# A change to a kernel

A Trainium2 kernel in raw Bass. Each change is traced through the code before it is run; then its result is given, and at the end why.

## The inputs

From the reference program:

~~~python
D_MODEL = 1024
BATCH = 1
SEQ = 256
DEPTH = 1
DEC_BATCH = 8
DEC_SEQ = 1
PAST_LEN = 1024
PAGE_SIZE = 128
HEAD_DIM = 64
D_ATTN = D_MODEL // 2
N_HEADS = D_ATTN // HEAD_DIM
N_KV_HEADS = N_HEADS // 4
GROUP = N_HEADS // N_KV_HEADS
WINDOW = 128
ATTN_BLOCK = 128
ROT_DIM = HEAD_DIM // 4
ROPE_THETA = 500000.0
D_RNN = D_MODEL - D_ATTN
N_RNN_BLOCKS = 8
RNN_BLOCK_W = D_RNN // N_RNN_BLOCKS
CONV_WIDTH = 4
LRU_C = 8.0
D_MIX = D_ATTN + D_RNN
KV_W = N_KV_HEADS * HEAD_DIM
D_IN = D_ATTN + 2 * KV_W + 2 * D_RNN
N_EXPERTS = 32
TOP_K = 4
D_FF_EXPERT = D_MODEL
SWIGLU_LIMIT = 7.0
SWIGLU_ALPHA = 1.702
MOE_BLOCK = 128
EPS = 1e-6
kernel_name = "hymba_swa_sink_rglru_moe_step"
~~~

The reference program's inputs, by name, type and shape:

~~~text
x_prompt: float32 [1, 256, 1024]
x_sample: float32 [8, 1, 1024]
cache_k: float32 [1, 8, 128, 2, 64]
cache_v: float32 [1, 8, 128, 2, 64]
state_conv: float32 [1, 8, 3, 512]
state_h: float32 [1, 8, 512]
g_mix_norm: float32 [1, 1024]
w_in: float32 [1, 1024, 1792]
g_q_norm: float32 [1, 64]
g_k_norm: float32 [1, 64]
attn_sinks: float32 [1, 8]
conv_w: float32 [1, 4, 512]
conv_b: float32 [1, 512]
w_lru_a: float32 [1, 8, 64, 64]
b_lru_a: float32 [1, 8, 64]
w_lru_x: float32 [1, 8, 64, 64]
b_lru_x: float32 [1, 8, 64]
lru_lambda: float32 [1, 512]
g_attn_out: float32 [1, 512]
g_rnn_out: float32 [1, 512]
w_out: float32 [1, 1024, 1024]
g_ffn_norm: float32 [1, 1024]
w_router: float32 [1, 1024, 32]
b_router: float32 [1, 32]
w_gate_up: float32 [1, 32, 1024, 2048]
b_gate_up: float32 [1, 32, 2048]
w_down: float32 [1, 32, 1024, 1024]
b_down: float32 [1, 32, 1024]
~~~

## The kernel

This version passes the check below. Parts that the changes do not touch are left out, as marked.

~~~python
from contextlib import ExitStack
import concourse.bass as bass
from concourse import mybir
F32 = mybir.dt.float32
I32 = mybir.dt.int32
U32 = mybir.dt.uint32
ALU = mybir.AluOpType
ACT = mybir.ActivationFunctionType
AX = mybir.AxisListType.X
P = 128
D = 1024
KT = D // P
# ... lines 13 to 15 left out
NT = 3
# ... lines 17 to 19 left out
HD = 64
NC = 4
DG = 512
E = 32
# ... lines 24 to 26 left out
CAP = 64
N_OVER = 16
ITEMS = E + N_OVER
PIECES = 6
GU = 4
SLOTS = 10
PIECE = 4 * FF
POS0 = 4096
EPS = 1e-6
SCALE = HD ** -0.5
LRU_C = 8.0
LIMIT = 7.0
ALPHA = 1.702
PAIRS = E // 2
ADDS = 8
EARLY = 1
BIAS = 12
ROUND = 5
PLACE = ((6, 7), (4, 5))
# ... lines 46 to 52 stand in the diff
R_CONV, R_H0, R_CW, R_CB, R_BA, R_BX, R_LAM, R_GR, R_GA, N_VROWS = 0, 24, 32, 36, 37, 38, 39, 40, 41, 42
def hybrid_layer(nc, a, o):
    ctx = ExitStack()
    with ctx:
        def sb(name, shape, dt=F32):
            return ctx.enter_context(nc.sbuf_tensor(name, shape, dt))
        def sem(name):
            return ctx.enter_context(nc.semaphore(name))
        EXTRA = 12222
        mem = sb("mem", [P, SLOTS * PIECE + EXTRA])
        ovi = sb("ovi", [1, 1 + N_OVER], I32)
        slot = [mem[:, PIECE * s:PIECE * s + PIECE] for s in range(SLOTS)]
        def beyond(n0, n):
            return mem[:, SLOTS * PIECE + n0:SLOTS * PIECE + n0 + n]
        small = beyond(64, 64)
        smx = beyond(128, 64).rearrange("p (a b) -> p a b", a=4)
        sink_p = beyond(202, 8)
        sink_s = beyond(210, 1)[0:64, :]
        gm = beyond(212, KT)
        gateT = beyond(0, T)[0:E, :]
        x_row = beyond(264, NT * D).rearrange("p (i n) -> p i n", i=NT)
        xg = x_row[:, 2, :]
        xq = beyond(3336, D // 4)
# ... lines 76 to 81 left out
        def cc(name, p0=0, p1=P):
            return beyond(*coff[name])[p0:p1, :]
        ident = cc("ident")
# ... lines 85 to 88 left out
        yT = beyond(3948, NC * T).rearrange("p (c t) -> p c t", c=NC)
        qk = beyond(5004, 5 * T).rearrange("p (c t) -> p c t", c=5)
        xc = beyond(6324, NC * T).rearrange("p (c t) -> p c t", c=NC)
        yg = xc
        xe = beyond(7380, NC * (3 + NP_)).rearrange("p (c t) -> p c t", c=NC)
        bd = beyond(8928, 8 * P).rearrange("p (a c n) -> p a c n", a=2, c=NC)
        kv_new = beyond(10916, 3 * P).rearrange("p (b n) -> p b n", b=3)
        vT = beyond(11300, T)
        wr = beyond(11564, KT * E).rearrange("p (k e) -> p k e", k=KT)
        brt = beyond(11820, E)
        qbd = beyond(11852, NS * 8).rearrange("p (b h) -> p b h", b=NS)
        vecg = beyond(11948, NC * N_VROWS + 10)
        vec = vecg[:, 0:NC * N_VROWS].rearrange("p (c r) -> p c r", c=NC)
        vg = vecg[:, NC * N_VROWS:]
        xs, ctmp, osum = (beyond(12126 + 32 * j, 32).rearrange("p (c b) -> p c b", c=NC) for j in range(3))
        ps = ctx.enter_context(nc.psum_tensor("ps", [P, 8, 512], F32))
# ... lines 105 to 115 left out
        xn_row = beyond(3948, 2 * WIDE).rearrange("p (i n) -> p i n", i=2)
        xnq = beyond(3948 + 2 * WIDE, D // 4 + 3)
        idxg = beyond(6264, 3)
        gft = beyond(6268, KT)
        g_sb = beyond(6324, DG)
        up_sb = beyond(6836, DG)
        act_sb = up_sb
        gated = beyond(7348, T)
        place_cols = beyond(7612, NT * ITEMS).rearrange("p (i m) -> p i m", i=NT)
        gate_cols = beyond(7756, NT * ITEMS).rearrange("p (i m) -> p i m", i=NT)
        chosen = beyond(7612, 2 * NT * ITEMS)
        xT_t = beyond(7900, KT * P)
        xT = xT_t.rearrange("p (k t) -> p k t", k=KT)
        bdf = beyond(8928, 8 * P)
        oh = bdf[:, 0:384]
        oht = bdf[:, 384:768]
        rt = bdf[:, 768:1024]
# ... lines 133 to 139 stand in the diff
        actT = g_sb.rearrange("p (j t) -> p j t", j=4)
        actT_first = xg[:, DG:D].rearrange("p (j t) -> p j t", j=4)
        LAST_PAIR = [(odd, j) for odd in range(2) for j in range(GU)] + [(odd, GU + h) for odd in range(2) for h in range(2)]
        w_out = [slot[3 - half].rearrange("p (c n) -> p c n", c=NC) for half in range(2)]
        scr = mem[:, 4 * PIECE:6 * PIECE]
        diag_x = [scr[:, P * i:P * i + P] for i in range(NT)]
        v0 = scr[0:KT, 384:512]
        ones_t = scr[:, 2200:2328]
        rb = scr[:, 2400:2400 + T]
        st10 = scr[0:10, 1400:1400 + T]
# ... lines 150 to 163 left out
        s_dT = scr[0:NS, 6408:6472]
        s_dg = scr[0:64, 6472:6480]
        st0 = scr[0:3, 6480:6992]
        st1 = x_row[0:NS, 2, 0:512]
        st2 = x_row[0:9, 2, 512:1024]
        rs_a, rs_r = smx[:, 0, 0:NT], smx[:, 1, 0:NT]
        s_id = sem("ident_and_gmix_landed")
        s_con, s_vrow, s_kc, s_vc, s_bd, s_misc, s_wout, s_gf = map(
            sem, ("const_landed", "vrows_landed", "kcache_landed", "vcache_landed",
                  "gatew_landed", "misc_landed", "wout_landed", "gffn_landed"))
# ... lines 174 to 180 stand in the diff
        names = ("ss_x", "ms_x", "rstd_x", "diag", "rb_mm", "rb_cp", "sum_o", "ht_tr", "ht_cp", "proj", "proj_cp", "y_cp", "gelu", "kc_tr", "kc_cp", "v_ev", "v_tr", "v_cp", "sqqk", "msqk", "ivqk", "rsqk", "qn", "rotd", "sin",
                 "bcd", "roped", "conv", "lam_in", "lamexp", "sp", "gate", "gate_s", "av", "u2", "us", "rnn", "mixed",
                 "sq_o", "ms_o", "iv_o", "rs_o",
                 "scores", "masked", "neg_m", "exps", "pn", "p_tr", "p_cp", "p_cp2", "pv", "o_cp", "qbd_r",
                 "sc_t", "sc_cp", "sc_tr", "s_rd", "s_neg", "s_exp", "s_pn", "s_ptr", "s_pcp", "s_pv",
                 "kr_tr", "krow_cp", "st_tr", "st_cp", "out_a", "xmid_a", "out_r", "xq_in", "xq", "xq_tr",
                 "xq_cp", "xmid", "wr_g", "xn1", "ss_f", "ms_f", "rstd_f",
                 "xnt_tr", "xnt_cp", "xnt_cp2", "logit", "topd", "tope", "mask", "posd", "ovd", "gt_tr", "gt_cp")
        S = {n: sem(n) for n in names}
        s_kout, s_tok, s_bdn, s_hout, s_cout, s_wout_r = map(sem, ("kv_stored", "tokens_landed", "down_bias_landed", "h_stored",
                                                             "conv_stored", "wout_rnn_landed"))
        m_used, m_gu, m_g, m_sig, m_act, m_atr, m_aT, m_ysb, m_xg, m_xT = map(
            sem, ("slot_used", "gateup_done", "g_done", "sigmoid_done", "act_done", "act_transposed", "actT_copied",
                  "y_copied", "rows_gathered", "xT_copied"))
        m_xr, m_xtr = map(sem, ("rows_copied", "rows_transposed"))
        m_idx, m_gated, m_oh, m_pl, m_add, m_up, s_out = map(
            sem, ("slots_known", "gates_placed", "pair_chosen",
                  "results_placed", "results_added", "up_done", "outputs_stored"))
# ... lines 199 to 205 stand in the diff
        XBANK = (4, 6)
        block = ctx.enter_context(nc.Block())
        def counter():
            n = {}
            def up(s, k=1):
                n[s.name] = n.get(s.name, 0) + k
                return n[s.name]
            return up
        @block.sync
        def _(sp):
# ... lines 216 to 220 left out
            sp.dma_start(ident, a["const"][:, 0:P]).then_inc(s_id, 16)
# ... lines 222 to 240 left out
            for j in range(1, len(CONST_GROUPS)):
                n0 = sum(GROUP_WIDTH[:j])
                sp.dma_start(beyond(con_at[j], GROUP_WIDTH[j]), a["const"][:, n0:n0 + GROUP_WIDTH[j]]).then_inc(s_con, 16)
            def load_piece(s, e, j):
                if j < GU:
                    src = w_gu[bass.ds(e * D + j * 2 * P, 2 * P), :].rearrange("(p t) n -> p t n", t=2)
                    sp.dma_start(slot[s].rearrange("p (t n) -> p t n", t=2), src).then_inc(s_slot[s], 16)
                else:
                    src = w_dn[bass.ds(e * FF + (j - GU) * 4 * P, 4 * P), :].rearrange("(p t) n -> p t n", t=4)
                    sp.dma_start(slot[s].rearrange("p (t n) -> p t n", t=4), src).then_inc(s_slot[s], 16)
            def load_first(i):
                load_piece(i, i // PIECES, i % PIECES)
# ... lines 253 to 256 left out
            sp.dma_start(w_out[1], a["w_out"][0, DG:D, :].rearrange("(c p) n -> p c n", p=P)).then_inc(s_wout_r, 16)
# ... lines 258 to 260 left out
            load_first(6)
            load_first(7)
            sp.wait_ge(S["pv"], 2)
            sp.wait_ge(S["ms_o"], 1)
            load_first(4)
            sp.wait_ge(S["s_pv"], 1)
            sp.wait_ge(s_cout, 32)
            load_first(5)
            sp.wait_ge(S["out_a"], 5)
            load_first(3)
# ... lines 271 to 279 stand in the diff
            sp.wait_ge(S["out_r"], 5)
            load_first(2)
            sp.wait_ge(S["logit"], NT)
            load_first(9)
            turn = ROUND * 2 * PIECES
            with sp.Fori(0, 2) as u:
                for n in range(turn):
                    x, j = divmod(SLOTS + n, PIECES)
                    sp.wait_ge(m_used, u * turn + (n + 1))
                    load_piece(n % SLOTS, u * (2 * ROUND) + x, j)
            sp.wait_ge(S["ovd"], 1)
            sp.dma_start(bias_dn, a["b_down"][0]).then_inc(s_bdn, 16)
            for i in range(2 * turn + SLOTS, (E - 2) * PIECES):
                sp.wait_ge(m_used, i - SLOTS + 1)
                load_piece(i % SLOTS, i // PIECES, i % PIECES)
            for i, (odd, j) in enumerate(LAST_PAIR, (E - 2) * PIECES):
                sp.wait_ge(m_used, i - SLOTS + 1)
                if i < E * PIECES - 1:
                    load_piece(i % SLOTS, E - 2 + odd, j)
                else:
                    src = w_dn[E * FF - 4 * P:E * FF, :].rearrange("(p t) n -> p t n", t=4)
                    dst = slot[i % SLOTS].rearrange("p (t n) -> p t n", t=4)
                    sp.dma_start(dst[:, 0:2, :], src[:, 0:2, :]).then_inc(s_slot[i % SLOTS], 16)
                    sp.dma_start(dst[:, 2:4, :], src[:, 2:4, :]).then_inc(s_last, 16)
            n_over = sp.value_load(ovi[0:1, 0:1], min_val=0, max_val=N_OVER // 2)
            with sp.If(n_over > 0):
                with sp.Fori(0, n_over) as m:
                    sp.wait_ge(m_used, m * (2 * PIECES) + E * PIECES)
                    for odd in range(2):
                        e = sp.value_load(ovi[0:1, bass.ds(m * 2 + 1 + odd, 1)], min_val=0, max_val=E - 1)
                        for j in range(PIECES):
                            again, s = divmod(PIECES * odd + j, SLOTS)
                            if again:
                                sp.wait_ge(m_used, m * (2 * PIECES) + (E * PIECES + s + 1))
                            load_piece(s, e, j)
            yp = o["y_prompt"][0]
            done = (PAIRS - 1) * ADDS
            sp.wait_ge(m_add, ADDS * n_over + (done + 4))
            sp.sem_inc(sp_passed, 1)
# ... lines 319 to 321 left out
            for i in range(2):
                for h in range(2):
                    sp.wait_ge(m_add, ADDS * n_over + (done + 5 + 2 * i + h))
                    sp.sem_inc(sp_passed, 1)
# ... lines 326 to 332 left out
        def _(pool):
# ... lines 334 to 351 left out
            pool.dma_start(brt[:, :], a["b_router"].to_broadcast([P, E])).then_inc(s_misc, 16)
            pool.dma_start(sink_p[:, :], a["attn_sinks"].to_broadcast([P, 8])).then_inc(s_misc, 16)
# ... lines 354 to 374 left out
            def per_channel(r):
                return vec[:, :, r:r + 1].to_broadcast([P, NC, NS])
            pool.wait_ge(s_misc, 16 * 11)
            pool.wait_ge(S["ht_cp"], 9)
            then(pool.tensor_tensor(wr[:, :, :], wr[:, :, :], vg[:, 2:2 + KT, None].to_broadcast([P, KT, E]), ALU.mult),
# ... lines 380 to 400 left out
            def sum_squares(n, sq, sqs):
# ... lines 402 to 404 left out
                then(pool.tensor_copy(sqs.rearrange("p (j s) -> p j s", s=NS),
                                      sq[:, 0, None, NP_:T].to_broadcast([P, P // NS, NS])), "sum_o")
# ... lines 407 to 414 left out
        def _(act):
# ... lines 416 to 434 left out
            for k in range(NT):
# ... lines 436 to 581 left out
            def copy_x(g, half):
                act.wait_ge(m_xtr, 2 * g + (half + 1))
                for j in range(4):
                    kt = 4 * half + j
                    act.activation(xT[:, kt, :], ps[:, XBANK[half], P * j:P * j + P], ACT.Copy,
                                   scale=gft[:, kt:kt + 1]).then_inc(m_xT, 1)
            def sigmoid(q, odd):
                act.wait_ge(m_g, q + 1)
                act.activation(sig_sb[odd], g_sb, ACT.Sigmoid, scale=ALPHA).then_inc(m_sig, 1)
            def copy_act(q, dst=actT):
# ... lines 592 to 608 stand in the diff
                copy_act(p * 2 + 1)
                if ahead:
                    copy_x(p + 1, 0)
                    copy_x(p + 1, 1)
            act.wait_ge(s_hout, 32)
            act.wait_ge(s_cout, 32)
            copy_rows(0, 0)
            copy_rows(0, 1)
            act.wait_ge(s_gf, 16)
            copy_x(0, 0)
            copy_x(0, 1)
# ... lines 620 to 626 stand in the diff
            copy_act(E - 2, actT_first)
            sigmoid(E - 1, 1)
            copy_act(E - 1)
            act.wait_ge(m_used, PIECES * E)
# ... lines 631 to 644 stand in the diff
            def then(ins, name=None):
                s = S[name] if name else s_dve
                n = up(s)
                ins.then_inc(s, 1)
                dve.wait_ge(s, n)
            def inv(dst, src, scale):
                then(dve.tensor_scalar(dst, src, scale, EPS, ALU.mult, ALU.add))
            def mean_x(k):
                i = SEQ[k]
                dve.wait_ge(S["ss_x"], k + 1)
# ... lines 655 to 657 left out
            def diag(k):
# ... lines 659 to 661 left out
                then(dve.tensor_scalar(diag_x[i][r, 0:ROWS[i]], ident[r, 0:ROWS[i]], small[r, 8 + i:9 + i], None,
# ... lines 663 to 694 left out
            cosb = cc("cos")[:, None, :].to_broadcast([P, 5, T])
            sinb = cc("sin")[:, None, :].to_broadcast([P, 5, T])
# ... lines 697 to 709 left out
            maskb = cc("mask")[:, None, :].to_broadcast([P, 8, 256])
# ... lines 711 to 726 left out
            def over_sums(n, pt, w_):
# ... lines 728 to 731 left out
                then(dve.tensor_tensor(pt[:, :, :], pt[:, :, :], sums[:, :, None].to_broadcast([P, 8, w_]), ALU.mult),
# ... lines 733 to 748 left out
            then(dve.tensor_scalar(small[:, 28:32], acc, -LRU_C / 2, None, ALU.mult), "sp")
            dve.wait_ge(S["sc_tr"], 1)
            then(dve.tensor_tensor(s_dg[:, :], ps[0:64, 6, 64:72], cc("diag", 0, 64), ALU.mult))
# ... lines 752 to 766 left out
            then(dve.tensor_scalar(s_dg[:, :], cc("diag", 0, 64), s_sb[:, 128:129], None, ALU.mult), "s_pn")
# ... lines 768 to 772 left out
            def attn_gain(n):
                return vec[:, :, R_GA:R_GA + 1].to_broadcast([P, NC, n])
# ... lines 775 to 823 left out
            inverse(rs_a, ps[:, 1, 0:NT], "iv_o")
# ... lines 825 to 831 left out
            inverse(rs_r, ps[:, 1, 8:8 + NT], "iv_o")
# ... lines 833 to 856 left out
            lg = rt[:, 64:160].rearrange("p (i e) -> p i e", i=NT)
            mx8 = rt[:, 0:24].rearrange("p (i k) -> p i k", i=NT)
            ix8 = rt[:, 24:48].bitcast(U32).rearrange("p (i k) -> p i k", i=NT)
            ex = rt[:, 48:60].rearrange("p (i k) -> p i k", i=NT)
            ixf, gt = (rt[:, 160 + 12 * j:172 + 12 * j].rearrange("p (i k) -> p i k", i=NT) for j in range(2))
            sm = rt[:, 220:223]
            msk = oht[:, 0:96].rearrange("p (i e) -> p i e", i=NT)
            ohv = oh.rearrange("p (i k e) -> p i k e", i=NT, k=TK)
            def top4(k):
# ... lines 866 to 871 left out
                then(dve.tensor_tensor(ex[:, i, :], mx8[:, i, 0:4], mx8[:, i, 0:1].to_broadcast([P, TK]),
# ... lines 873 to 875 left out
                then(dve.tensor_tensor(ohv[:, i], cc("iota")[:, None, :].to_broadcast([P, TK, E]),
                                       ixf[:, i, :, None].to_broadcast([P, TK, E]), ALU.is_equal))
                if i == 2:
                    then(dve.tensor_scalar(ohv[:, i], ohv[:, i], cc("valid"), None, ALU.mult))
                then(dve.tensor_reduce(msk[:, i, :], ohv[:, i].rearrange("p k e -> p e k"), AX, ALU.add), "mask")
            def gates(k):
# ... lines 882 to 886 left out
                then(dve.tensor_tensor(ohv[:, i], ohv[:, i], gt[:, i, :, None].to_broadcast([P, TK, E]), ALU.mult))
                then(dve.tensor_reduce(gate_cols[:, i, 0:E], ohv[:, i].rearrange("p k e -> p e k"), AX, ALU.add))
            def places(k):
# ... lines 890 to 894 left out
                dve.tensor_tensor(oneh[:, i, :].rearrange("p (a s) -> p a s", a=2),
                                  cc("slot")[:, None, :].to_broadcast([P, 2, CAP]),
                                  place_cols[:, i, 0:2, None].to_broadcast([P, 2, CAP]),
# ... lines 898 to 910 left out
            top4(0)
            copy_q()
            top4(1)
            mean_f(2)
            places(0)
            places(1)
            top4(2)
            places(2)
            for k in range(NT):
                gates(k)
            then(dve.tensor_copy(xn_row[:, :, D], cc("tok")[:, 0:2]))
            then(dve.tensor_copy(xnq[:, D // 4:D // 4 + 1], cc("tok")[:, 2:3]))
            put_gates(slice(0, 2))
            slotb = cc("slot")[:, None, None, :].to_broadcast([P, NT, 2, CAP])
            def choose(g):
                dve.tensor_tensor(oneh.rearrange("p i (a s) -> p i a s", a=2), slotb,
                                  place_cols[:, :, bass.ds(g * 2, 2)][:, :, :, None].to_broadcast([P, NT, 2, CAP]),
                                  ALU.is_equal).then_inc(m_oh, 1)
                put_gates(bass.ds(g * 2, 2))
            cnt, ext, incl, excl = rt[:, 64:96], rt[:, 96:128], rt[:, 128:160], oh[:, 0:E]
            dve.wait_ge(S["posd"], NT + 1)
            then(dve.tensor_copy(cnt, ps[:, 3, 0:E]))
            exps, nth = rt[:, 160:160 + N_OVER], rt[:, 176:176 + N_OVER]
            m8 = oh[:, 128:128 + 8 * E].rearrange("p (m e) -> p m e", e=E)
            sel8 = oht[:, 0:8 * E].rearrange("p (m e) -> p m e", e=E)
            def over_e(row):
                return row[:, None, :].to_broadcast([P, 8, E])
            def over_counts():
                then(dve.tensor_scalar(ext, cnt, float(CAP), None, ALU.is_gt))
                for j in range(2, -(-T // CAP)):
                    then(dve.scalar_tensor_tensor(out=ext, in0=cnt, scalar=float(CAP * j), in1=ext,
# ... lines 942 to 944 left out
            def over_half(h):
                r8 = slice(8 * h, 8 * h + 8)
                m_b = cc("iota")[:, r8, None].to_broadcast([P, 8, E])
                then(dve.tensor_tensor(m8, over_e(incl), m_b, ALU.is_le))
                then(dve.tensor_reduce(exps[:, r8], m8, AX, ALU.add))
                then(dve.tensor_tensor(sel8, over_e(cc("iota")), exps[:, r8, None].to_broadcast([P, 8, E]),
# ... lines 951 to 953 left out
                then(dve.tensor_tensor(nth[:, r8], nth[:, r8], cc("iota")[:, r8], ALU.subtract))
                then(dve.tensor_scalar(nth[:, r8], nth[:, r8], float(CAP), -float(CAP), ALU.mult, ALU.add))
                for i in range(NT):
                    for t in (place_cols, gate_cols):
                        then(dve.tensor_tensor(m8, sel8, over_e(t[:, i, 0:E]), ALU.mult))
                        then(dve.tensor_reduce(t[:, i, E + 8 * h:E + 8 * h + 8], m8, AX, ALU.add))
                    then(dve.tensor_tensor(place_cols[:, i, E + 8 * h:E + 8 * h + 8], place_cols[:, i, E + 8 * h:E + 8 * h + 8],
                                           nth[:, r8], ALU.add))
            def over_list():
                ov = rt[0:1, 192:193 + N_OVER]
                twice = rt[0:1, 210:210 + N_OVER // 2]
                then(dve.tensor_scalar(twice, cc("iota", 0, 1)[:, 0:N_OVER // 2], 2.0, None, ALU.mult))
                then(dve.tensor_scalar(twice, twice, incl[0:1, E - 1:E], None, ALU.is_lt))
                then(dve.tensor_reduce(ov[:, 0:1], twice, AX, ALU.add))
                then(dve.tensor_scalar(ov[:, 1:], exps[0:1, :], float(E - 1), None, ALU.min))
                then(dve.tensor_copy(ovi[:, :], ov), "ovd")
            def slots_of(g):
                dve.wait_ge(m_xr, g * 2 + 2)
                dve.tensor_copy(idxg, ps[:, 7, 256:259]).then_inc(m_idx, 1)
            def place_gates(p):
                dve.wait_ge(m_idx, p + 1)
                for a_ in range(2):
                    r = slice(64 * a_, 64 * a_ + 64)
                    dve.tensor_scalar(gated[r, :], tokens[r, :], idxg[r, 0:1], idxg[r, 1 + a_:2 + a_], ALU.is_equal,
                                      ALU.mult).then_inc(m_gated, 1)
            def add(n):
                dve.wait_ge(m_pl, 3 * n + 1)
                for j in range(4):
                    r = slice(32 * j, 32 * j + NS)
# ... lines 983 to 988 left out
            def activate(q, odd):
# ... lines 990 to 999 left out
                dve.tensor_tensor(act_sb, up_sb, sig_sb[odd], ALU.mult).then_inc(m_act, 1)
            def copy_y(q, odd):
                dve.wait_ge(m_used, PIECES * q + PIECES)
                for n in range(2):
                    dve.tensor_copy(y_sb[n][64 * odd:64 * odd + 64, :], ps[64 * n:64 * n + 64, 0, :]).then_inc(m_ysb, 1)
            def pair(p, ahead, between=(), first=False):
                if ahead:
                    choose(p + 1)
                activate(p * 2, 0)
                if not first:
                    dve.wait_ge(m_add, ADDS * p - ADDS)
                    add(p - 1)
                copy_y(p * 2, 0)
                place_gates(p)
                for part in between:
                    part()
                activate(p * 2 + 1, 1)
                if ahead:
                    dve.wait_ge(m_gated, 2 * p + 2)
                    slots_of(p + 1)
                copy_y(p * 2 + 1, 1)
                if not first:
                    dve.wait_ge(m_add, ADDS * p)
            dve.wait_ge(S["gt_tr"], 1)
            dve.tensor_copy(idxg, ps[:, 7, 256:259]).then_inc(m_idx, 1)
            dve.wait_ge(s_tok, 16)
            pair(0, True, (over_counts, lambda: over_half(0)), first=True)
            pair(1, True, (lambda: over_half(1), over_list))
            with dve.Fori(2, PAIRS - 1) as p:
                pair(p, True)
            activate(E - 2, 0)
            dve.wait_ge(m_add, ADDS * (PAIRS - 2))
            add(PAIRS - 2)
            place_gates(PAIRS - 1)
            activate(E - 1, 1)
            dve.wait_ge(m_used, PIECES * E - 2)
            for n in range(2):
                dve.tensor_copy(y_sb[n][0:64, :], ps[64 * n:64 * n + 64, 0, :]).then_inc(m_ysb, 1)
            dve.wait_ge(m_used, PIECES * E)
            dve.tensor_copy(y_sb[0][64:128, :], ps[0:64, 3, :]).then_inc(m_ysb, 1)
            dve.wait_ge(m_add, ADDS * (PAIRS - 1))
            n_over = dve.value_load(ovi[0:1, 0:1], min_val=0, max_val=N_OVER // 2)
            with dve.If(n_over > 0):
                with dve.Fori(0, n_over) as m:
                    choose(m + PAIRS)
                    slots_of(m + PAIRS)
                    pair(m + PAIRS, False)
            dve.wait_ge(m_add, ADDS * n_over + ADDS * (PAIRS - 1))
            add(n_over + PAIRS - 1)
        @block.tensor
        def _(pe):
            def transpose(out, in_, k):
                return pe.transpose(out, in_, ident[0:k, 0:k])
            pe.wait_ge(s_id, 32)
            transpose(ps[:, 6, 0:KT], v0, KT)
            def h_block(n, kt):
                for i in range(NT):
                    r = slice(0, ROWS[i])
# ... lines 1058 to 1077 left out
            pe.wait_ge(S["diag"], NT)
            for i in range(NT):
# ... lines 1080 to 1103 left out
            for c in range(5):
                pe.wait_ge(S["sqqk"], c + 1)
                mm = pe.matmul(ps[0:10, 0, 0:T], cc("ind10")[:, 10 * c:10 * c + 10], sqq[:, c, :],
                               start=(c == 0), stop=(c == 4))
            mm.then_inc(S["msqk"], 1)
            for c in range(5):
                pe.wait_ge(S["qn"], c + 1)
                mm = pe.matmul(ps[:, 2 + c, 0:T], cc("rot"), qk[:, c, :], start=True, stop=True)
# ... lines 1112 to 1119 left out
            for c in range(5):
                for g in range(2):
                    pick = ident[0:10, 2 * c + g:2 * c + g + 1].to_broadcast([10, HD])
                    mm = pe.matmul(ps[64 * g:64 * g + 64, 2 + c, 0:T], pick, st10, start=True, stop=True)
# ... lines 1124 to 1235 left out
            def mean_squares(sq, sqs, col, name):
                for i in range(NT):
                    lhs = sqs if i == 2 else sq[:, 0, P * i:P * i + P]
                    mm = pe.matmul(ps[:, 1, col + i:col + i + 1], lhs, cc("mean"), start=True, stop=True)
# ... lines 1240 to 1300 left out
            pe.matmul(ps[:, 3, 16:17], cc("same"), small[:, 38:39], start=True, stop=True).then_inc(S["xq_tr"], 1)
            logits_sample()
            msk = oht[:, 0:96].rearrange("p (i e) -> p i e", i=NT)
            def count_before(i):
                for j in range(i + 1):
                    if i != j:
                        lhs = cc("ones", 0, ROWS[j])
                    else:
                        lhs = cc("trq" if i == 2 else "tri", 0, ROWS[j])
# ... lines 1310 to 1343 left out
            for j in range(NT):
                mm = pe.matmul(ps[:, 3, 0:E], cc("ones", 0, ROWS[j]), msk[0:ROWS[j], j, :],
                               start=(j == 0), stop=(j == NT - 1))
# ... lines 1347 to 1356 left out
            def x_transposes(g, half):
                pe.wait_ge(m_xr, 2 * g + (half + 1))
                pe.sem_inc(m_passed, 1)
                for j in range(4):
                    c = 512 * half + 2 * P * (j // 2) + j % 2
                    mm = transpose(ps[:, XBANK[half], P * j:P * j + P], xg[:, c:c + 2 * P - 1:2], P)
                mm.then_inc(m_xtr, 1)
            def slot_sums():
                for i in range(NT):
                    r = slice(0, ROWS[i])
                    pe.matmul(ps[:, 7, 256:259], oneh[r, i, :], (xnq[r, D // 4:] if i == 2 else xn_row[r, i, D:WIDE]), start=(i == 0), stop=(i == NT - 1))
            def first_gates():
                pe.wait_ge(m_oh, NT + 2)
                slot_sums()
# ... lines 1371 to 1377 stand in the diff
                    total = -(-(E * PIECES - s) // SLOTS)
                    pe.wait_ge(s_slot[s], r * (32 if s < 2 * PIECES - SLOTS else 16) + 16 * (total + again + 1))
                else:
                    pe.wait_ge(s_slot[s], r * (16 * ROUND * 2 * PIECES // SLOTS) + 16 * (again + 1))
                return slot[s]
            def piece_last(odd, j):
                return (E - 2) * PIECES + LAST_PAIR.index((odd, j))
            def gate_up(p, r, odd, pieces, over=False, first=False):
                for kt in range(KT):
                    if first:
                        pe.wait_ge(m_xT, kt + 1)
                    if first and kt == 4:
                        first_gates()
                    if kt % 2 == 0:
                        w = landed(r, pieces + kt // 2, over)
                    for n in range(2):
                        for h in range(2):
                            c = 2048 * (kt % 2) + 1024 * h + 512 * n
                            mm = pe.matmul(ps[64 * h:64 * h + 64, 1 + n, :], xT[:, kt, 64 * odd:64 * odd + 64],
# ... lines 1397 to 1409 stand in the diff
                for j in range(4):
                    mm = transpose(ps[:, 3, P * j:P * j + P], act_sb[:, j:j + 4 * P - 3:4], P)
                mm.then_inc(m_atr, 1)
            def down(p, r, odd, pieces, over, ahead=False):
                pe.wait_ge(m_aT, p * 2 + (odd + 1))
                for h in range(2):
                    w = landed(r, pieces + GU + h, over)
                    for j in range(4):
                        for n in range(2):
                            mm = pe.matmul(ps[64 * n:64 * n + 64, 0, :], actT[:, j, 64 * h:64 * h + 64],
# ... lines 1420 to 1422 left out
                    if ahead and h == 0:
                        x_transposes(p + 1, 1)
            down_biases = [bias_dn[:, 512 * n:512 * n + 512] for n in range(2)]
            def place_quarters(biases=False):
                terms = [(gated, y_sb)] + ([(gateT, down_biases)] if biases else [])
                for n, (lhs, rows) in enumerate(terms):
                    for j in range(4):
                        c = slice(256 * (j % 2), 256 * (j % 2) + 256)
                        mm = pe.matmul(ps[32 * j:32 * j + NS, 0, 0:256], lhs[:, NP_:T], rows[j // 2][:, c],
                                       start=(n == 0), stop=(n == len(terms) - 1))
                mm.then_inc(m_pl, 1)
            def place_half(i, h, biases=False):
                return pe.matmul(ps[:, PLACE[i][h], :], gated[:, P * i:P * i + P], y_sb[h], start=True, stop=not biases)
            def place_bias(i, h):
                return pe.matmul(ps[:, PLACE[i][h], :], gateT[:, P * i:P * i + P], down_biases[h], start=False, stop=True)
            def pair(p, r, i, ahead, first=False, biases=False, over=False):
                if not first:
                    pe.wait_ge(m_xT, p * KT + KT)
                gate_up(p, r, 0, i, over, first)
                pe.wait_ge(m_idx, p + 1)
                if first:
                    act_transposes(p * 2)
                else:
                    pe.wait_ge(m_ysb, p * 4)
                    pe.wait_ge(m_gated, p * 2)
                    if biases:
                        pe.wait_ge(s_bdn, 16)
                        pe.wait_ge(S["gt_cp"], 1)
                    pe.sem_inc(m_passed, 1)
                    place_quarters(biases)
                    place_half(0, 0, biases)
                    mm = place_half(0, 1, biases)
                    if biases:
                        place_bias(0, 0)
                        mm = place_bias(0, 1)
                    mm.then_inc(m_pl, 1)
                    place_half(1, 0, biases)
                    act_transposes(p * 2)
                    mm = place_half(1, 1, biases)
                    if biases:
                        place_bias(1, 0)
                        mm = place_bias(1, 1)
                    mm.then_inc(m_pl, 1)
                    pe.wait_ge(m_add, p * ADDS - 4)
                down(p, r, 0, i, over)
                gate_up(p, r, 1, i + PIECES, over)
                if ahead:
                    pe.wait_ge(m_oh, p * 3 + (NT + 5))
                    if not first:
                        pe.wait_ge(m_add, p * ADDS)
                    pe.sem_inc(m_passed, 1)
                    gather()
                act_transposes(p * 2 + 1)
                if ahead:
                    x_transposes(p + 1, 0)
                pe.wait_ge(m_ysb, p * 4 + 2)
                down(p, r, 1, i + PIECES, over, ahead)
            def down_last(odd, h, lhs, bank):
                w = landed(0, piece_last(odd, GU + h), False)
                for j in range(4):
                    if odd and h and j == 2:
                        pe.wait_ge(s_last, 16)
                    for n in range(2):
                        mm = pe.matmul(ps[64 * n:64 * n + 64, bank, :], lhs[:, j, 64 * h:64 * h + 64],
                                       w[:, 1024 * j + 512 * n:1024 * j + 512 * n + 512],
                                       start=(h == 0 and j == 0), stop=(h == 1 and j == 3))
                mm.then_inc(m_used, 1)
            def pair_last():
                p = PAIRS - 1
                pe.wait_ge(m_xT, p * KT + KT)
                gate_up(p, 0, 0, piece_last(0, 0))
                pe.wait_ge(m_ysb, p * 4)
                pe.wait_ge(m_gated, p * 2)
                pe.wait_ge(m_idx, p + 1)
                place_quarters()
                place_half(0, 0)
                place_half(0, 1).then_inc(m_pl, 1)
                place_half(1, 0)
                act_transposes(p * 2)
                place_half(1, 1).then_inc(m_pl, 1)
                gate_up(p, 0, 1, piece_last(1, 0))
                pe.wait_ge(m_aT, p * 2 + 1)
                pe.wait_ge(m_add, p * ADDS - 4)
                down_last(0, 0, actT_first, 0)
                act_transposes(p * 2 + 1)
                down_last(0, 1, actT_first, 0)
                pe.wait_ge(m_aT, p * 2 + 2)
                down_last(1, 0, actT, 3)
                down_last(1, 1, actT, 3)
            def gather_first(g):
                pe.wait_ge(m_oh, g * 3 + (NT + 2))
                pe.wait_ge(m_add, g * ADDS - ADDS)
                pe.sem_inc(m_passed, 1)
                gather()
# ... lines 1517 to 1520 left out
            for p in range(EARLY):
                pair(p, 0, 2 * PIECES * p, True, first=(p == 0))
            with pe.Fori(0, 2) as r:
                for p in range(EARLY, EARLY + ROUND):
                    pair(r * ROUND + p, r, 2 * PIECES * p, True)
            for p in range(EARLY + 2 * ROUND, PAIRS - 1):
                pair(p, 0, 2 * PIECES * p, True, biases=(p == BIAS))
            pe.wait_ge(S["ovd"], 1)
            n_over = pe.value_load(ovi[0:1, 0:1], min_val=0, max_val=N_OVER // 2)
            pair_last()
            with pe.If(n_over > 0):
                with pe.Fori(0, n_over) as m:
                    gather_first(m + PAIRS)
                    pair(m + PAIRS, m, 0, False, over=True)
            pe.wait_ge(m_ysb, n_over * 4 + 4 * PAIRS)
            pe.wait_ge(m_gated, n_over * 2 + 2 * PAIRS)
            pe.sem_inc(m_passed, 1)
            place_quarters()
            place_half(0, 0)
            place_half(0, 1).then_inc(m_pl, 1)
            place_half(1, 0)
            place_half(1, 1).then_inc(m_pl, 1)
def constants(np):
    c = {n: np.zeros((P, w), np.float32) for n, w in CONST_SIZES}
    i = np.arange(P)
    c["ident"][i, i] = 1
    for n in range(5):
        c["ind10"][i, 10 * n + 2 * n + i // HD] = 1.0 / HD
    c["mean"][:] = 1.0 / DG
# ... lines 1550 to 1553 left out
    pos = np.concatenate([np.arange(NP_), np.full(NS, 1024)]).astype(np.float32)
    inv_f = np.float32(500000.0) ** (-np.arange(0, 16, 2, dtype=np.float32) / np.float32(16))
    ang = (pos[:, None] * inv_f[None, :]).astype(np.float32)
    c["cos"][:] = 1
    for g in (0, HD):
        for b in (0, 8):
            c["cos"][g + b:g + b + 8] = np.cos(ang).T
            c["sin"][g + b:g + b + 8] = np.sin(ang).T
    c["mask"][:, 0:P] = np.where(i[None, :] >= i[:, None], 0, -1e30)
    c["mask"][:, P:] = np.where(i[None, :] <= i[:, None], 0, -1e30)
    c["iota"][:] = np.arange(E)
# ... lines 1565 to 1572 stand in the diff
    c["slot"][:] = POS0 + np.arange(CAP)[None, :]
    c["tok"][:] = np.arange(NT)[None, :] * P + i[:, None]
    c["tok"][:, 2] = NP_ + i % 32
    con = np.concatenate([c[n] for n, _ in CONST_SIZES], axis=1)
    tokens = np.zeros((P, T), np.float32) + np.arange(T, dtype=np.float32)
    return {"const": con, "tokens": tokens}
_INS = ["x_prompt", "x_sample", "cache_k", "cache_v", "state_conv", "state_h", "g_mix_norm", "w_in", "g_q_norm",
        "g_k_norm", "attn_sinks", "conv_w", "conv_b", "w_lru_a", "b_lru_a", "w_lru_x", "b_lru_x", "lru_lambda",
        "g_attn_out", "g_rnn_out", "w_out", "g_ffn_norm", "w_router", "b_router", "w_gate_up", "b_gate_up",
        "w_down", "b_down"]
_OUTS = [("y_prompt", (1, 256, 1024)), ("y_sample", (8, 1, 1024)),
# ... lines 1584 to 1604 left out
~~~

## The check

Each version is built for the chip and then run in the instruction-level simulator with its race detector on. The run must end, and the outputs must be finite and agree with the reference within bounds. A version can fail by a data race, a semaphore race, a deadlock, NaN or inf, wrong values, a read of memory that it has not written, or a refusal by the build. The simulator fills memory that was never written with NaN and refuses most reads of bytes that still belong to an earlier tile.

## Change 1, to the kernel above

~~~diff
--- before.py
+++ after.py
@@ -46,7 +46,7 @@
 CONST_GROUPS = [[("ident", 128)],
                 [("ind10", 50), ("rot", 128), ("cos", T), ("sin", T), ("mask", 256)],
                 [("diag", NS), ("mean", 1), ("valid", 1)],
-                [("selb", 2 * 64), ("slot", CAP), ("iota", E), ("tok", NT)],
+                [("slot", CAP), ("iota", E), ("tok", NT)],
                 [("tri", P), ("ones", P), ("same", P), ("trq", P)]]
 CONST_SIZES = [c for group in CONST_GROUPS for c in group]
 GROUP_WIDTH = [sum(w for _, w in group) for group in CONST_GROUPS]
@@ -133,7 +133,6 @@
         bias_dn = bdf[0:E, :]
         y_sb = [beyond(9952 + DG * j, DG) for j in range(2)]
         b_gu_t = beyond(10976, DG)
-        b_gu = [[b_gu_t[64 * odd + 32 * n:64 * odd + 32 * n + 2, :] for n in range(2)] for odd in range(2)]
         oneh = beyond(11564, NT * P).rearrange("p (i s) -> p i s", i=NT)
         tokens = beyond(11948, T)
         sig_sb = [xg[:, 0:DG], xT_t[:, 0:DG]]
@@ -174,7 +173,7 @@
         s_x = [sem(f"x_landed{i}") for i in range(NT)]
         s_win = [sem(f"win_landed{k}") for k in range(KT)]
         s_slot = [sem(f"slot_landed{j}") for j in range(SLOTS)]
-        s_bgu = [sem(f"gu_bias_landed{j}") for j in range(2)]
+        s_bgu = sem("gu_biases_landed")
         s_zero = sem("zeroed")
         s_last = sem("last_half_piece_landed")
         s_dve, s_act, s_pool = sem("dve_step"), sem("act_step"), sem("pool_step")
@@ -199,7 +198,6 @@
         m_passed, sp_passed = sem("pe_waits_passed"), sem("sp_waits_passed")
         w_gu = a["w_gate_up"].rearrange("l e k n -> (l e k) n")
         w_dn = a["w_down"].rearrange("l e k n -> (l e k) n")
-        bgu_v = a["b_gate_up"].rearrange("l e (h n c) -> n (l e h) c", h=2, n=2)
         GBANK = (0, 2, 3, 4, 5, 0, 2, 3)
         LBANK = (0, 2, 1)
         QBANK = (4, 5, 6, 7)
@@ -271,9 +269,8 @@
             sp.wait_ge(S["st_tr"], 3)
             load_first(8)
             sp.wait_ge(s_kout, 16 * 7)
-            for odd in range(2):
-                for n in range(2):
-                    sp.dma_start(b_gu[odd][n], bgu_v[n][2 * odd:2 * odd + 2, :]).then_inc(s_bgu[odd], 16)
+            for b in range(4):
+                sp.dma_start(b_gu_t[E * b:E * b + E, :], a["b_gate_up"][0][:, DG * b:DG * b + DG]).then_inc(s_bgu, 16)
             sp.dma_start(tokens, a["tokens"][:, :]).then_inc(s_tok, 16)
             sp.dma_start(gft.rearrange("p (k t) -> p k t", t=2),
                          a["g_ffn_norm"][0].rearrange("(k p t) -> p k t", p=P, t=2)).then_inc(s_gf, 16)
@@ -592,17 +589,10 @@
                 act.wait_ge(m_atr, q + 1)
                 act.activation(dst[:, :, :], ps[:, 3, :].rearrange("p (j t) -> p j t", j=4),
                                ACT.Copy).then_inc(m_aT, 1)
-            def bias_gu(odd, e):
-                for n in range(2):
-                    act.dma_start(b_gu[odd][n], bgu_v[n][bass.ds(e * 2, 2), :]).then_inc(s_bgu[odd], 16)
-            def pair(p, ahead, biases):
+            def pair(p, ahead):
                 sigmoid(p * 2, 0)
-                if biases:
-                    bias_gu(0, p * 2 + 2)
                 copy_act(p * 2)
                 sigmoid(p * 2 + 1, 1)
-                if biases:
-                    bias_gu(1, p * 2 + 3)
                 if ahead:
                     copy_rows(p + 1, 0)
                     copy_rows(p + 1, 1)
@@ -620,7 +610,7 @@
             act.wait_ge(S["gt_tr"], 1)
             act.activation(gateT, ps[0:E, 0, 0:T], ACT.Copy).then_inc(S["gt_cp"], 1)
             with act.Fori(0, PAIRS - 1) as p:
-                pair(p, True, True)
+                pair(p, True)
             act.wait_ge(S["ovd"], 1)
             n_over = act.value_load(ovi[0:1, 0:1], min_val=0, max_val=N_OVER // 2)
             sigmoid(E - 2, 0)
@@ -631,14 +621,11 @@
             act.activation(y_sb[1][64:128, :], ps[64:128, 3, :], ACT.Copy).then_inc(m_ysb, 1)
             with act.If(n_over > 0):
                 with act.Fori(0, n_over) as m:
-                    for odd in range(2):
-                        e = act.value_load(ovi[0:1, bass.ds(m * 2 + 1 + odd, 1)], min_val=0, max_val=E - 1)
-                        bias_gu(odd, e)
                     copy_rows(m + PAIRS, 0)
                     copy_rows(m + PAIRS, 1)
                     copy_x(m + PAIRS, 0)
                     copy_x(m + PAIRS, 1)
-                    pair(m + PAIRS, False, False)
+                    pair(m + PAIRS, False)
         @block.vector
         def _(dve):
             up = counter()
@@ -1371,7 +1358,6 @@
                 for i in range(NT):
                     mm = transpose(ps[0:E, 0, P * i:P * i + ROWS[i]], gate_cols[0:ROWS[i], i, 0:E], ROWS[i])
                 mm.then_inc(S["gt_tr"], 1)
-            selb = cc("selb").rearrange("p (h m) -> p h m", h=2)
             def landed(r, i, over):
                 again, s = divmod(i, SLOTS)
                 if over:
@@ -1382,7 +1368,9 @@
                 return slot[s]
             def piece_last(odd, j):
                 return (E - 2) * PIECES + LAST_PAIR.index((odd, j))
-            def gate_up(p, r, odd, pieces, over=False, first=False):
+            def gate_up(e, r, odd, pieces, over=False, first=False):
+                if first:
+                    pe.wait_ge(s_bgu, 64)
                 for kt in range(KT):
                     if first:
                         pe.wait_ge(m_xT, kt + 1)
@@ -1397,13 +1385,10 @@
                                            w[:, c:c + 512], start=(kt == 0), stop=False)
                     if kt % 2:
                         mm.then_inc(m_used, 1)
-                pe.wait_ge(s_bgu[odd], p * 32 + 32)
-                pe.sem_inc(m_passed, 1)
                 for n in range(2):
                     for h in range(2):
-                        row = 64 * odd + 32 * n
-                        mm = pe.matmul(ps[64 * h:64 * h + 64, 1 + n, :], selb[row:row + 2, h, :], b_gu[odd][n],
-                                       start=False, stop=True)
+                        pick = ident[:, bass.ds(e + E * (2 * h + n), 1)].to_broadcast([P, 64])
+                        mm = pe.matmul(ps[64 * h:64 * h + 64, 1 + n, :], pick, b_gu_t, start=False, stop=True)
                 mm.then_inc(m_gu, 1)
             def act_transposes(q):
                 pe.wait_ge(m_act, q + 1)
@@ -1435,10 +1420,10 @@
                 return pe.matmul(ps[:, PLACE[i][h], :], gated[:, P * i:P * i + P], y_sb[h], start=True, stop=not biases)
             def place_bias(i, h):
                 return pe.matmul(ps[:, PLACE[i][h], :], gateT[:, P * i:P * i + P], down_biases[h], start=False, stop=True)
-            def pair(p, r, i, ahead, first=False, biases=False, over=False):
+            def pair(p, r, i, ahead, first=False, biases=False, over=False, experts=None):
                 if not first:
                     pe.wait_ge(m_xT, p * KT + KT)
-                gate_up(p, r, 0, i, over, first)
+                gate_up(experts[0] if over else p * 2, r, 0, i, over, first)
                 pe.wait_ge(m_idx, p + 1)
                 if first:
                     act_transposes(p * 2)
@@ -1465,7 +1450,7 @@
                     mm.then_inc(m_pl, 1)
                     pe.wait_ge(m_add, p * ADDS - 4)
                 down(p, r, 0, i, over)
-                gate_up(p, r, 1, i + PIECES, over)
+                gate_up(experts[1] if over else p * 2 + 1, r, 1, i + PIECES, over)
                 if ahead:
                     pe.wait_ge(m_oh, p * 3 + (NT + 5))
                     if not first:
@@ -1490,7 +1475,7 @@
             def pair_last():
                 p = PAIRS - 1
                 pe.wait_ge(m_xT, p * KT + KT)
-                gate_up(p, 0, 0, piece_last(0, 0))
+                gate_up(p * 2, 0, 0, piece_last(0, 0))
                 pe.wait_ge(m_ysb, p * 4)
                 pe.wait_ge(m_gated, p * 2)
                 pe.wait_ge(m_idx, p + 1)
@@ -1500,7 +1485,7 @@
                 place_half(1, 0)
                 act_transposes(p * 2)
                 place_half(1, 1).then_inc(m_pl, 1)
-                gate_up(p, 0, 1, piece_last(1, 0))
+                gate_up(p * 2 + 1, 0, 1, piece_last(1, 0))
                 pe.wait_ge(m_aT, p * 2 + 1)
                 pe.wait_ge(m_add, p * ADDS - 4)
                 down_last(0, 0, actT_first, 0)
@@ -1531,7 +1516,9 @@
             with pe.If(n_over > 0):
                 with pe.Fori(0, n_over) as m:
                     gather_first(m + PAIRS)
-                    pair(m + PAIRS, m, 0, False, over=True)
+                    experts = [pe.value_load(ovi[0:1, bass.ds(m * 2 + 1 + odd, 1)], min_val=0, max_val=E - 1)
+                               for odd in range(2)]
+                    pair(m + PAIRS, m, 0, False, over=True, experts=experts)
             pe.wait_ge(m_ysb, n_over * 4 + 4 * PAIRS)
             pe.wait_ge(m_gated, n_over * 2 + 2 * PAIRS)
             pe.sem_inc(m_passed, 1)
@@ -1565,8 +1552,6 @@
     c["tri"][:] = i[:, None] < i[None, :]
     c["ones"][:] = 1
     c["diag"][:] = (i[:, None] // 8) == np.arange(NS)[None, :]
-    for h in range(2):
-        c["selb"][h::32, 64 * h:64 * h + 64] = 1
     c["same"][:] = i[:, None] % 32 == i[None, :] % 32
     c["trq"][:] = i[:, None] < i[None, :] % 32
     c["valid"][:, 0] = i % 32 < NS
~~~

### Trace

1. The hunks in order.
   - Const groups: `selb` (128 columns) leaves group 3, so its width goes from 227 to 99.
   - The `b_gu` two-row views go; `b_gu_t = beyond(10976, DG)` stays.
   - `s_bgu` becomes one semaphore, and `bgu_v` goes.
   - SP: four DMAs fill `b_gu_t` by 32-row blocks, each adding 16 to `s_bgu`.
   - ACT: `bias_gu`, its calls and its two register loads go; `pair` loses an argument.
   - PE: the `selb` view goes. `gate_up` takes an expert `e`, waits `s_bgu` for 64 once, and drops the per-expert wait and the `m_passed` increment. The bias matmul takes a column of `ident` as stationary and `b_gu_t` as moving.
   - PE `pair`, `pair_last` and the overflow loop pass experts; the overflow loop loads them from `ovi`.
   - `constants`: the `selb` fill goes.

2. Layout of the biases. The old view was `"l e (h n c) -> n (l e h) c", h=2, n=2`, so a bias column is 1024h + 512n + c. The new DMA `b` puts columns 512b to 512b+511 of expert e on partition 32b + e. With b = 2h + n the start is 1024h + 512n, the same column. The pick is `ident[:, bass.ds(e + E * (2 * h + n), 1)]`, column e + 32(2h + n), whose only one sits on that partition.
   For e=0: columns 0, 32, 64, 96 as (h,n) goes 00, 01, 10, 11. For e=13, h=1, n=0: column 77, partition 77 = 32·2+13, bias columns 1024 to 1535. For e=31, h=n=1: column 127, the last of `ident`. The weight slice `c = 2048 * (kt % 2) + 1024 * h + 512 * n` uses the same h and n for `ps[64 * h:64 * h + 64, 1 + n, :]`. Values agree.

3. Operand shapes. Stationary is [128, 64], a step-0 broadcast of one column; moving is [128, 512] fp32; output is 64 partitions by 512, one 2 KiB bank. The contraction is now over all 128 rows instead of two. The kernel already picks this way with `ident[0:10, 2 * c + g:2 * c + g + 1].to_broadcast([10, HD])`. What is new is a register-held column on a PE operand. DVE has the same form in `place_cols[:, :, bass.ds(g * 2, 2)]` followed by a broadcast, but that is another engine. An fp32 column start is always 4-byte aligned, which is the alignment the Trainium skill's SBUF page asks for. Nothing printed forbids the form on PE; a small build risk remains.

4. Does 0 times an unwritten row give NaN? All 128 rows now take part. The blocks 0–31, 32–63, 64–95 and 96–127 are all written, 512 columns each, from `a["b_gate_up"][0]` of shape [32, 2048]. No row is left over.

5. Completion of the load. Four DMAs of 16 make 64, and the only printed wait is `pe.wait_ge(s_bgu, 64)`. As the Trainium skill's DMA page says, only the full count means the data landed; here it is the total of every increment, so sharing the semaphore is harmless. Nothing writes `b_gu_t` afterwards in printed code, so later pairs on the same PE queue need no second wait: `first=(p == 0)` runs first, and its odd gate_up follows in program order.

6. Could moving that wait ahead of the kt loop make a cycle? SP issues the bias DMAs after `S["st_tr"]` 3 and `s_kout` 112, and before its `gft` load on `s_gf`. ACT does `act.wait_ge(s_gf, 16)` before `copy_x(0, 0)`, which feeds `m_xT`. The first gate_up needed `m_xT` 1 anyway, and that lies behind a later SP instruction than the biases. SP's wait on `S["out_r"]` comes after them too. Nothing in SP's path to the bias DMAs waits for gate_up. No cycle.

7. The wider write over older data. Columns 10976 to 11487 cover part of `kv_new` (10916 to 11299) and part of `vT` (11300 to 11563). Formerly eight rows were overwritten, now all 128. Is some old reader on the other rows unordered? SP has passed `S["pv"]` 2, `S["s_pv"]` 1, `S["out_a"]` 5, `S["st_tr"]` 3 and `s_kout` 16·7 before the DMAs. These put the attention reads of the new values and the cache stores behind it. The individual reads of `vT` stand in left-out lines. The names `v_tr`, `v_cp` and the kv store suggest `vT` feeds `kv_new`, which is stored; that chain would close them. The old rows 0, 32, 64 and 96 already met any reader covering a whole quadrant.

8. Later neighbours. `y_sb` ends at 9952 + 1024 = 10976, exactly the start of `b_gu_t`; `oneh` starts at 11564, above 11488. `bias_dn` is in `bdf`, ending at 9952. `gated`, `place_cols` and `xT_t` lie below 8928. No printed expert-phase buffer lands in the bias rows, which matters because they must live to the last overflow pair.

9. Is `ident` alive through the experts? `transpose` uses `ident[0:k, 0:k]` in `act_transposes` and `x_transposes` with k=128 in every pair, so all its rows and columns must hold until then. Group 0's width is unchanged. `con_at` and `coff` are in left-out lines; group 3 only shrinks, and SP's `n0 = sum(GROUP_WIDTH[:j])` matches the concatenation over `CONST_SIZES`, both derived from the same list. `slot`, `iota` and `tok` are reached through `cc` by name. No printed line still reads `selb`.

10. The expert indices. Pair 0: e = 0 and 1. The loop with r in 0..1 and p in 1..5 passes `r * ROUND + p`: r=0, p=1 gives 2 and 3; r=1, p=5 gives p=10, experts 20 and 21. The static pairs 11 to 14 give 22 to 29; `pair_last` gives 30 and 31. This matches SP's `load_piece(s, e, j)` order, where before the last pair piece 6e + j belongs to expert e, and the last pair goes by `LAST_PAIR`.
   In overflow trip m, PE loads `ovi[0, 2m + 1 + odd]`, the entries SP uses for the weights. With `max_val=E - 1` the column reaches at most 127. `n_over` is at most 8, so the index reaches 16, the last of 17 entries. DVE writes `ovi` once under "ovd", and PE has passed `pe.wait_ge(S["ovd"], 1)`. The old code on PE used m + PAIRS only for semaphore counts; the new `e` is not derived from it in that branch.

11. Removed waits and increments. With ACT's reloads gone, `s_bgu[odd] >= p * 32 + 32` has no producer to track. The removed `m_passed` increment accompanied that wait; no printed line waits on `m_passed`, so no visible count shifts. ACT's `pair` still does `sigmoid`, `copy_act`, `sigmoid`, `copy_rows`, `copy_act`, `copy_x`, with `m_sig` and `m_aT` counts unchanged. Both call sites match the new signature.

12. Accumulation. The weights start at kt=0 with `start=True`; the four bias matmuls use `start=False, stop=True` on the same two banks and quadrants, adding to already written columns. `mm.then_inc(m_gu, 1)` stays on the last one, and per the Trainium skill's TensorE page matmuls complete in program order, so `m_gu` still covers all four.

13. Weighing. The riskiest new access is the resident 128-row bias block read by every pair. `pe.wait_ge(s_bgu, 64)` together with SP's `sp.wait_ge(s_kout, 16 * 7)` closes it on the printed lines. The leftover doubts are the register-addressed stationary operand and unseen readers of the old rows. The forecast is that the version passes.

Verdict before the run: it passes the check (chance of passing: 84 in 100).

### Result

The version was refused by the build.

~~~text
AssertionError: a register-held lhsT / LDWEIGHTS address is not supported with float32 operands
  line 1036, in hybrid_layer: @block.tensor
  line 1510, in _: pair(r * ROUND + p, r, 2 * PIECES * p, True)
  line 1426, in pair: gate_up(experts[0] if over else p * 2, r, 0, i, over, first)
  line 1391, in gate_up: mm = pe.matmul(ps[64 * h:64 * h + 64, 1 + n, :], pick, b_gu_t, start=False, stop=True)
~~~

## Trying a fix

Step 3 of the trace left this as a build risk. The refusal "a register-held lhsT / LDWEIGHTS address is not supported with float32 operands" names pick, a float32 column of ident at bass.ds(e + E * (2 * h + n), 1). It surfaces at line 1510, where r * ROUND + p becomes register-held.

~~~diff
--- before.py
+++ after.py
@@ -134,4 +134,5 @@
         y_sb = [beyond(9952 + DG * j, DG) for j in range(2)]
         b_gu_t = beyond(10976, DG)
+        picks = [beyond(11488 + 4 * odd, 4) for odd in range(2)]
         oneh = beyond(11564, NT * P).rearrange("p (i s) -> p i s", i=NT)
         tokens = beyond(11948, T)
@@ -175,4 +176,5 @@
         s_slot = [sem(f"slot_landed{j}") for j in range(SLOTS)]
         s_bgu = sem("gu_biases_landed")
+        s_pick = sem("bias_picks_written")
         s_zero = sem("zeroed")
         s_last = sem("last_half_piece_landed")
@@ -955,4 +957,7 @@
                 then(dve.tensor_scalar(ov[:, 1:], exps[0:1, :], float(E - 1), None, ALU.min))
                 then(dve.tensor_copy(ovi[:, :], ov), "ovd")
+            def pick_bias(odd, e):
+                dve.tensor_copy(picks[odd][:, :, None],
+                                ident.rearrange("p (b e) -> p b e", e=E)[:, :, bass.ds(e, 1)]).then_inc(s_pick, 1)
             def slots_of(g):
                 dve.wait_ge(m_xr, g * 2 + 2)
@@ -994,4 +999,6 @@
                     choose(p + 1)
                 activate(p * 2, 0)
+                if ahead:
+                    pick_bias(0, p * 2 + 2)
                 if not first:
                     dve.wait_ge(m_add, ADDS * p - ADDS)
@@ -1003,4 +1010,5 @@
                 activate(p * 2 + 1, 1)
                 if ahead:
+                    pick_bias(1, p * 2 + 3)
                     dve.wait_ge(m_gated, 2 * p + 2)
                     slots_of(p + 1)
@@ -1011,4 +1019,6 @@
             dve.tensor_copy(idxg, ps[:, 7, 256:259]).then_inc(m_idx, 1)
             dve.wait_ge(s_tok, 16)
+            pick_bias(0, 0)
+            pick_bias(1, 1)
             pair(0, True, (over_counts, lambda: over_half(0)), first=True)
             pair(1, True, (lambda: over_half(1), over_list))
@@ -1029,4 +1039,7 @@
             with dve.If(n_over > 0):
                 with dve.Fori(0, n_over) as m:
+                    for odd in range(2):
+                        e = dve.value_load(ovi[0:1, bass.ds(m * 2 + 1 + odd, 1)], min_val=0, max_val=E - 1)
+                        pick_bias(odd, e)
                     choose(m + PAIRS)
                     slots_of(m + PAIRS)
@@ -1369,5 +1382,5 @@
             def piece_last(odd, j):
                 return (E - 2) * PIECES + LAST_PAIR.index((odd, j))
-            def gate_up(e, r, odd, pieces, over=False, first=False):
+            def gate_up(q, r, odd, pieces, over=False, first=False):
                 if first:
                     pe.wait_ge(s_bgu, 64)
@@ -1386,7 +1399,9 @@
                     if kt % 2:
                         mm.then_inc(m_used, 1)
+                pe.wait_ge(s_pick, q + 1)
+                pe.sem_inc(m_passed, 1)
                 for n in range(2):
                     for h in range(2):
-                        pick = ident[:, bass.ds(e + E * (2 * h + n), 1)].to_broadcast([P, 64])
+                        pick = picks[odd][:, 2 * h + n:2 * h + n + 1].to_broadcast([P, 64])
                         mm = pe.matmul(ps[64 * h:64 * h + 64, 1 + n, :], pick, b_gu_t, start=False, stop=True)
                 mm.then_inc(m_gu, 1)
@@ -1421,8 +1436,8 @@
             def place_bias(i, h):
                 return pe.matmul(ps[:, PLACE[i][h], :], gateT[:, P * i:P * i + P], down_biases[h], start=False, stop=True)
-            def pair(p, r, i, ahead, first=False, biases=False, over=False, experts=None):
+            def pair(p, r, i, ahead, first=False, biases=False, over=False):
                 if not first:
                     pe.wait_ge(m_xT, p * KT + KT)
-                gate_up(experts[0] if over else p * 2, r, 0, i, over, first)
+                gate_up(p * 2, r, 0, i, over, first)
                 pe.wait_ge(m_idx, p + 1)
                 if first:
@@ -1451,5 +1466,5 @@
                     pe.wait_ge(m_add, p * ADDS - 4)
                 down(p, r, 0, i, over)
-                gate_up(experts[1] if over else p * 2 + 1, r, 1, i + PIECES, over)
+                gate_up(p * 2 + 1, r, 1, i + PIECES, over)
                 if ahead:
                     pe.wait_ge(m_oh, p * 3 + (NT + 5))
@@ -1517,7 +1532,5 @@
                 with pe.Fori(0, n_over) as m:
                     gather_first(m + PAIRS)
-                    experts = [pe.value_load(ovi[0:1, bass.ds(m * 2 + 1 + odd, 1)], min_val=0, max_val=E - 1)
-                               for odd in range(2)]
-                    pair(m + PAIRS, m, 0, False, over=True, experts=experts)
+                    pair(m + PAIRS, m, 0, False, over=True)
             pe.wait_ge(m_ysb, n_over * 4 + 4 * PAIRS)
             pe.wait_ge(m_gated, n_over * 2 + 2 * PAIRS)
~~~

PE now takes each stationary column from a fixed address; DVE copies the four columns of ident through its own register offset. PE waits for s_pick q + 1, and DVE rewrites a pick only after activate has consumed the preceding use's output. Columns 11488 to 11495 lie between b_gu_t and oneh. The remaining risks are a left-out user of those columns, the wait on m_gu, which likely stands in activate's left-out lines, and the build's handling of the strided copy. Chance of passing: 85 in 100.

The patched version passed the check.

The run confirms that the bias matmul builds and passes once its stationary operand has a fixed address; it was not run on a chip. The patch cures the fault for the check and keeps the resident biases. The load-once wait is no longer the only bias ordering: a per-expert wait, an `m_passed` increment and a second semaphore come back, and eight columns and two DVE copies per pair are new. The guess about `activate`'s left-out wait and the overflow hunk are not tested alone. The eight columns lie inside the old `vT`, whose readers stand in left-out lines, so their order before the first picks cannot be read from the printed code.

## Why change 1 failed

The rule comes from the message alone: a float32 stationary operand of this build needs an address known when the kernel is built. For pairs unrolled in Python, `e` is a plain integer; inside `with pe.Fori(0, 2) as r` it is (5r + 1)·2 at the first call, a register value. The overflow loop's loaded `experts` would break the same rule (not run). Before the change, `selb[row:row + 2, h, :]` had a fixed address.

On a chip. The build refuses this version, so no program exists and nothing reaches a chip.

On a chip. The build refuses this version, so no program exists and nothing reaches a chip.

The trace in hindsight. Step 3 went wrong. It named "a register-held column on a PE operand" as new, noted that the DVE precedent is "another engine", and then let it go with "Nothing printed forbids the form on PE". That took the absence of a rule as permission, although the closing step still ranked it as a doubt.

The printed code offered a sign: `load_piece` and `choose` use `bass.ds` in DMAs and on DVE, while the PE operands printed in the kernel before the change, such as `xT[:, kt, 64 * odd:64 * odd + 64]`, have addresses fixed by Python integers. That sign does not state the refusal, which only the message does.

Step 10 worked out `r * ROUND + p` as numbers, without noting that in this loop the value is held in a register. Step 13's choice of the resident bias block as the riskiest access was therefore misplaced; no fault there is shown, and the patched version keeps that block.

To carry over. When a change makes the address of an fp32 matmul's stationary operand depend on a loop register or a loaded value, treat it as refused by this build; check whether the index is a Python integer at every call site, loops included.
